# A change to a kernel

A Trainium2 kernel in raw Bass. Each change is traced through the code before it is run; then its result is given, and at the end why.

## The inputs

From the reference program:

~~~python
D_MODEL = 2048
BATCH = 1
SEQ = 256
DEPTH = 1
DEC_BATCH = 8
DEC_SEQ = 1
PAST_LEN = 2048
PAGE_SIZE = 128
EPS = 1e-6
MIX_WIDTH = D_MODEL
GLA_WIDTH = MIX_WIDTH // 2
GDN_WIDTH = MIX_WIDTH - GLA_WIDTH
GLA_HEADS = 4
GLA_DV = GLA_WIDTH // GLA_HEADS
GLA_DK = GLA_DV // 2
GLA_KW = GLA_HEADS * GLA_DK
GLA_GATE_RANK = 16
GLA_GATE_TEMP = 16.0
GDN_HEADS = 8
GDN_DV = GDN_WIDTH // GDN_HEADS
GDN_DK = GDN_DV
GDN_KW = GDN_HEADS * GDN_DK
GDN_VW = GDN_HEADS * GDN_DV
GDN_CONV_DIM = 2 * GDN_KW + GDN_VW
CONV_W = 4
CHUNK = 64
N_MEM = 256
XA_HEADS = 4
XA_HD = D_MODEL // XA_HEADS
D_FF = ((8 * D_MODEL + 767) // 768) * 256
IN_SIZES = (GLA_KW, GLA_KW, GLA_WIDTH, GLA_WIDTH, GLA_GATE_RANK, GDN_CONV_DIM, GDN_VW, GDN_HEADS, GDN_HEADS)
IN_COLS = sum(IN_SIZES)
kernel_name = "hybrid_gla_gdn_memory_decoder"
~~~

The reference program's inputs, by name, type and shape:

~~~text
x_prompt: float32 [1, 256, 2048]
x_sample: float32 [8, 1, 2048]
mem_prompt: float32 [1, 256, 2048]
cache_mem_k: float32 [1, 8, 256, 4, 512]
cache_mem_v: float32 [1, 8, 256, 4, 512]
state_gla: float32 [1, 8, 4, 128, 256]
state_gdn: float32 [1, 8, 8, 128, 128]
state_conv: float32 [1, 8, 3, 3072]
g_mix: float32 [1, 2048]
w_in: float32 [1, 2048, 7200]
gla_w_gate2: float32 [1, 16, 512]
gla_b_gate: float32 [1, 512]
gla_g_out: float32 [1, 256]
gdn_conv_w: float32 [1, 4, 3072]
gdn_a_log: float32 [1, 8]
gdn_dt_bias: float32 [1, 8]
gdn_g_out: float32 [1, 128]
w_out: float32 [1, 2048, 2048]
g_xattn: float32 [1, 2048]
g_mem: float32 [1, 2048]
xa_w_q: float32 [1, 2048, 2048]
xa_w_k: float32 [1, 2048, 2048]
xa_w_v: float32 [1, 2048, 2048]
xa_w_o: float32 [1, 2048, 2048]
g_ffn: float32 [1, 2048]
ffn_w_gate: float32 [1, 2048, 5632]
ffn_w_up: float32 [1, 2048, 5632]
ffn_w_down: float32 [1, 5632, 2048]
g_final: float32 [2048]
~~~

## The kernel

This version passes the check below. Parts that the changes do not touch are left out, as marked.

~~~python
from contextlib import ExitStack
import concourse.bass as bass
from concourse import mybir
F32 = mybir.dt.float32
R32 = mybir.dt.float32r
U32 = mybir.dt.uint32
ACT = mybir.ActivationFunctionType
ALU = mybir.AluOpType
AX_X = mybir.AxisListType.X
ds = bass.ds
P = 128
D = 2048
KT = D // P
T = 256
NB = 8
TT = T + NB
NC = T // P
EPS = 1e-6
GH, GDK, GDV = 4, 128, 256
HB = 8
RANK = 16
CT = 3 * HB
# ... lines 23 to 30 left out
XH, XD = 4, 512
NM = 256
DFF = 5632
HALF_K = DFF // 2 // P
DK_ = HALF_K // 2
GAIN_MIX, GAIN_X, GAIN_MEM, GAIN_FFN, GAIN_FINAL, GAIN_GATE_B, GAIN_GLA, GAIN_GDN = 0, 16, 32, 48, 64, 80, 84, 86
# ... lines 37 to 42 stand in the diff
BOTH = (6, 4)
LAST_U = (6, 7, 4, 5)
UNIT_CREDIT = 2
LO_CREDIT = 4
# ... lines 47 to 53 left out
        self.name, self.slots, self.k, self.s0, self.u0, self.t0 = name, slots, k, s0, u0, t0
        self.down = k == DK_
        self.wide = name in ("mem_k", "mem_v")
        self.loops = slots // 2
        self.narrow = self.down or name == "gu1"
        self.per = 2 if self.down else 4
        self.cols = TT
# ... lines 61 to 72 left out
def build(nc, a, o):
    PH = plan()
    LAST = PH["dn1"]
    with ExitStack() as ctx:
# ... lines 77 to 81 left out
        def place(name, shape, dt, at=None):
            n = 4
            for d in shape[1:]:
                n *= d
            if at is None:
                at = Here.at
                Here.at += (n + 31) // 32 * 32
            return nc.alloc_sbuf_tensor_at(name, shape, dt, offset=at)
        cols = place("cols", [P, 87], F32)
# ... lines 91 to 93 left out
        ones = place("ones", [P, P], F32)
# ... lines 95 to 97 left out
        consts = place("consts", [P, 2], F32)
# ... lines 99 to 108 left out
        raw = place("raw", [P, 2, KT, 256], F32)
        C0 = Here.at
        w_hi = [place(f"w_hi{b}", [P, KT, P], R32) for b in range(2)]
        w_lo = [place(f"w_lo{b}", [P, KT, P], R32) for b in range(2)]
# ... lines 113 to 115 left out
        M0 = Here.at
        cv = place("cv", [P, CT, TT], F32)
        gla = place("gla", [P, 32, TT], F32)
# ... lines 119 to 131 left out
        UNIT = 16 * P * 4
# ... lines 133 to 150 left out
        ges = place("ges", [P, GH, NB], F32, CONVW0)
        gqe = place("gqe", [P, GH * NB, GH * NB], F32, C0)
        grow = place("grow", [GH * NB, GDV], F32, C0 + 4096)
        gkq = place("gkq", [P, GH, NB], F32, G0 + 256)
# ... lines 155 to 163 stand in the diff
        vb = place("vb", [P, 16, P], F32, C0 + 7 * UNIT)
        rlen = place("rlen", [P, 16, TT], F32, B0 - 8 * TT)
# ... lines 166 to 172 stand in the diff
        kbg = place("kbg", [P, HB, P], F32, B0 + 4096)
        nw = place("nw", [P, HB, P], F32, B0 + 8192)
        bs1 = place("bs1", [P, HB, P], F32, B0 + 12288)
# ... lines 176 to 193 stand in the diff
        q = place("q", [P, KT, TT], F32, Q0)
        kT = place("kT", [P, KT, NM], F32, Q0 + 4 * KT * TT)
        vm = place("vm", [P, 2, D], F32, Q0 + 4 * KT * (TT + NM))
        mrows = place("mrows", [P, 2, D], F32, Q0 + 4 * KT * (TT + NM))
        R1 = Q0 + 4 * KT * (TT + NM) + 8 * D
        pick_row = place("pick_row", [P, NB], R32, R1)
        q_hi = place("q_hi", [P, XH, 4, 2, NB], R32, SSQ0)
# ... lines 201 to 224 left out
        ps = ctx.enter_context(nc.psum_tensor("ps", [P, 8, 512], F32))
        W4 = 4
        raw_landed = [sem(f"raw_landed{b}") for b in range(2)]
        hi_split = sem("hi_split")
        lo_split = sem("lo_split")
        units_done = sem("units_done")
        acc_free = sem("acc_free")
# ... lines 232 to 261 left out
        gla_gated = sem("gla_gated")
        o_gated = sem("o_gated")
        o_hi = sem("o_hi")
# ... lines 265 to 312 left out
        def load(sp, ph, i, j):
            s = ph.s0 + 2 * i + j
            r = (ph.s0 + j) % 2
            sp.wait_ge(lo_split, 2 * s + 1)
# ... lines 317 to 326 left out
            elif ph.down:
                k0 = (HALF_K if ph.name == "dn1" else 0) + j * DK_
# ... lines 329 to 335 left out
            for dst, src in parts:
                sp.dma_start(dst, src).then_inc(raw_landed[r], 16)
        def unit_of(ph, i, u):
            s = ph.s0 + u // 2
            return s % 2, 32 * (s // 2 + i + 1), u % 2, (ph.u0 + u) % 2, ph.u0 + 4 * i + u
        def split_hi(act, ph, i, u):
            r, landed, half, b, n = unit_of(ph, i, u)
            act.wait_ge(raw_landed[r], landed)
            act.wait_ge(units_done, n + 1)
            act.activation(w_part(ph, w_hi[b]), raw_part(ph, r, half), ACT.Copy)\
               .then_inc(hi_split, 1)
        def split_lo(dve, ph, i, u):
            r, landed, half, b, n = unit_of(ph, i, u)
            dve.wait_ge(hi_split, n + 1)
            dve.tensor_tensor(w_part(ph, w_lo[b]), raw_part(ph, r, half), w_part(ph, w_hi[b]), ALU.subtract)\
               .then_inc(lo_split, 1)
        def products(pe, ph, i, u, hi, lo, k0=0):
# ... lines 353 to 356 left out
            if first:
                pe.wait_ge(acc_free, t + (3 if ph.narrow else 1))
            pe.wait_ge(lo_split, n + 1 + LO_CREDIT)
            kk = k0 + (DK_ * (u // 2) if ph.down else 0)
            for k in range(ph.k):
                for m, (w, v) in enumerate(((w_lo, hi), (w_hi, lo), (w_hi, hi))):
                    mm = pe.matmul(ps[:, acc(ph, u), 0:ph.cols], w[b][:, k, :], v[:, kk + k, 0:ph.cols],
# ... lines 364 to 369 stand in the diff
            b, n = (ph.u0 + u) % 2, ph.u0 + 4 * g + u
            t = ph.t0 + 2 * g
            if u == 0:
                pe.wait_ge(acc_free, t + 2)
            pe.wait_ge(lo_split, n + 1 + LO_CREDIT)
            hi, lo = wide(w_hi[b][:, :, :]), wide(w_lo[b][:, :, :])
# ... lines 376 to 381 left out
            mm.then_inc(units_done, 1)
# ... lines 383 to 391 left out
        def acc(ph, u):
            return (ph.t0 + (u % 2 if ph.down else u)) % 4
        def phase_pe(pe, ph, hi, lo):
            with pe.Fori(0, ph.loops) as i:
                for u in range(4):
                    products(pe, ph, i, u, hi, lo)
        N = {}
        for name in ("turned scalars prep gla_pre gla_exp gla_lvl gla_scored gla_picked gla_turned "
# ... lines 400 to 406 stand in the diff
                     "gla_eexp gla_la gla_bgate").split():
            N[name] = sem(name)
        def W(eng, name, n):
            eng.wait_ge(N[name], n)
        def tile_wait(eng, ph, i, u):
            eng.wait_ge(units_done, ph.u0 + 4 * i + u + 1 + UNIT_CREDIT)
        def out_of(ph, u):
            return ps[:, acc(ph, u), 0:ph.cols]
        def dve_take(dve):
            R = rstd[:, :]
            def residual(ph, i, u, base, gain):
                n = i * 2 + (u - 2) if ph.down else i * 4 + u
                tile_wait(dve, ph, i, u)
                dve.tensor_tensor(x[:, ds(n, 1), :], x[:, ds(n, 1), :], out_of(ph, u), ALU.add).then_inc(x_ready, 1)
                dve.wait_ge(x_ready, n + base + KT + 1)
                if gain is not None:
                    g = cols[:, ds(n + gain, 1)]
                    dve.tensor_scalar(act_hi[:, ds(n, 1), :], x[:, ds(n, 1), :], g, None, ALU.mult).then_inc(x_split, 1)
                    dve.wait_ge(x_split, n + base + 1)
                    dve.scalar_tensor_tensor(out=act_lo[:, ds(n, 1), :], in0=x[:, ds(n, 1), :], scalar=g,
                                             in1=act_hi[:, ds(n, 1), :], op0=ALU.mult, op1=ALU.subtract)\
                       .then_inc(acc_free, 1)
            def scaled(dst, r):
                def f(ph, i, u):
                    tile_wait(dve, ph, i, u)
                    dve.tensor_tensor(dst[:, ds(i * 4 + u, 1), 0:ph.cols], out_of(ph, u), r, ALU.mult)\
                       .then_inc(acc_free, 1)
                return f
            def gdn(ph, i, u):
# ... lines 436 to 439 left out
                dve.tensor_tensor(pre[:, b, 3:3 + TT], out_of(ph, u), R, ALU.mult).then_inc(acc_free, 1)
                dve.wait_ge(acc_free, ph.t0 + n + 1 + ACC_CREDIT)
# ... lines 442 to 453 left out
            def gate_up(half):
                def f(ph, i, u):
# ... lines 456 to 459 left out
                    if u % 2 == 0:
                        dve.tensor_tensor(g_s[:, b, :], out_of(ph, u), R, ALU.mult).then_inc(acc_free, 1)
                        return
                    dve.tensor_tensor(u_s[:, b, :], out_of(ph, u), R, ALU.mult).then_inc(acc_free, 1)
                    dve.wait_ge(gate_act, c + 1)
                    dve.wait_ge(acc_free, ph.t0 + 4 * i + u + 1 + ACC_CREDIT)
# ... lines 466 to 472 left out
            def down(last):
                def f(ph, i, u):
# ... lines 475 to 479 left out
                    ins.then_inc(acc_free, 1)
# ... lines 481 to 488 left out
        def heads_of(bank):
            return ps[:, bank, :].rearrange("p (u t) -> p u t", u=4)
# ... lines 491 to 494 left out
        def _(sp):
# ... lines 496 to 519 left out
            sp.wait_ge(units_done, PH["w_out"].u0 + UNIT_CREDIT)
# ... lines 521 to 527 left out
            sp.dma_start(new_rows[0:NB, :], gvrow[:, :]).then_inc(new_rows_kept, 16)
            sp.wait_ge(lo_split, PH["w_out"].u0 + LO_CREDIT)
            sp.dma_start(bst[:, :, :, :], a["state_gdn"][0].rearrange("b h k v -> k b h v")).then_inc(N["bst_landed"], 16)
            W(sp, "gla_out", 3)
            sp.dma_start(o["gla_p"][0, 0].rearrange("h k v -> k h v"), gsf[:, :, :]).then_inc(N["state_out"], 16)
# ... lines 533 to 539 stand in the diff
            def rest(name, first):
                ph = PH[name]
                if first:
                    with sp.Fori(1, ph.loops) as i:
# ... lines 544 to 555 left out
            def piece_in(p):
# ... lines 557 to 559 left out
                elif p < EARLY_PIECES + RING:
                    sp.wait_ge(units_done, PH["mem_k"].u0 + UNIT_CREDIT)
# ... lines 562 to 565 left out
                dst, landed, _ = piece_at(p)
# ... lines 567 to 571 left out
                sp.dma_start(dst[:, :, :], part.rearrange("(m p) d -> p m d", p=P)).then_inc(landed, 16)
# ... lines 573 to 609 left out
        def _(pool):
# ... lines 611 to 654 left out
            def taken(ph):
                return lambda n: pool.wait_ge(acc_free, n + ph.t0 + 1 + ACC_CREDIT)
            squares(1, lambda n: pool.wait_ge(x_ready, n + 1), x, TT)
            pool.wait_ge(acc_free, PH["w_out"].t0 + ACC_CREDIT)
# ... lines 659 to 669 left out
            for m in range(2):
                for s in range(2):
                    ins = pool.tensor_copy(sqk[:, m:NB:2, 16 * m + s:16 * m + s + 34 * HB - 33:34],
                                           cv[:, 8 * s:8 * s + 8, T + m:TT:2].rearrange("p h b -> p b h"))
# ... lines 674 to 679 stand in the diff
                                   diag[:, :].unsqueeze(1).broadcast_to([P, 4, P]), ALU.mult).then_inc(N["gdn_bt"], 1)
            W(pool, "y_done", 4 * (SQUARE_LEVELS - 1) + 1)
            for g in range(4):
                v = QK[:, 4 * g:4 * g + 4, :]
                pool.tensor_tensor(v, v, tri[:, :].unsqueeze(1).broadcast_to([P, 4, P]), ALU.mult)\
                    .then_inc(N["gdn_qkm"], 1)
            squares(2, taken(PH["w_out"]), x, TT)
# ... lines 687 to 698 left out
        def _(pe):
            def turn(dst, src):
                return pe.transpose(dst, src, ident[0:src.shape[0], 0:src.shape[0]])
            def sum_squares(k, width):
                pe.wait_ge(ssq_ready, KT * k)
                pe.matmul(ps[:, 7, 0:width], ones[:, :], ssq[:, 0:width], start=True, stop=True).then_inc(sum_ready, 1)
# ... lines 705 to 734 left out
            pe.wait_ge(acc_free, PH["w_out"].t0 + ACC_CREDIT)
# ... lines 736 to 824 left out
            def pairs(g):
                b0 = 4 * (g % 2)
# ... lines 827 to 842 left out
            pe.wait_ge(N["bst_landed"], 16)
# ... lines 844 to 861 left out
            def sample_rows():
# ... lines 863 to 869 left out
                pe.matmul(ps[:, 1, 2 * 64:3 * 64], ones[:, :], skq[:, :, :].rearrange("p b h -> p (b h)"),
                          start=True, stop=True).then_inc(N["gdn_sbc"], 1)
# ... lines 872 to 901 left out
            def both(g):
# ... lines 903 to 905 left out
                b0 = BOTH[g % 2]
# ... lines 907 to 941 left out
            W(pe, "gdn_kbg", 3)
            W(pe, "gdn_qkm", 5)
            for g in range(2):
                for n in range(4):
# ... lines 946 to 987 stand in the diff
                if h:
                    W(pe, "s_dot", (10, 18, 26)[h - 1] - 6 + 1 + 2)
                for d in range(4):
                    mm = turn(ps[0:2 * NB, 6, d * P:(d + 1) * P], q_both[:, h, d, :, :].rearrange("p m b -> p (m b)"))
                mm.then_inc(q_turned, 1)
            def spread_query(n):
                W(pe, "s_dot", n + 1)
                if n in (0, 6, 14, 22):
                    pe.wait_ge(q_kept, (0, 6, 14, 22).index(n) + 1)
# ... lines 997 to 1118 left out
        MX, SUM, REC, MSUM, MRSTD = range(5)
        SCALE = XD ** -0.5
        @block.scalar
        def _(act):
            def split(ph, i, u):
                split_hi(act, ph, i, u)
            def rms(k, width, n):
                act.wait_ge(sum_ready, k)
                act_link(act, act.activation(rstd[:, 0:width], ps[:, 7, 0:width], ACT.Ln, scale=1.0 / n,
                                             bias=consts[:, 0:1]))
                act.activation(rstd[:, 0:width], rstd[:, 0:width], ACT.Exp, scale=-0.5).then_inc(rstd_ready, 1)
            def none(ph, i, u):
# ... lines 1131 to 1143 left out
            def output_gate(t0):
                def f(ph, i, u):
                    act.wait_ge(acc_free, ph.t0 + 4 * i + u + 1 + ACC_CREDIT)
                    v = gla[:, ds(i * 4 + (16 + t0 + u), 1), :]
                    act.activation(v, v, ACT.Silu).then_inc(N["silu_g"], 1)
                return f
            def gate_take(ph, i, u):
                if u % 2 == 0:
                    act.wait_ge(acc_free, ph.t0 + 4 * i + u + 1 + ACC_CREDIT)
# ... lines 1153 to 1201 left out
            def run(name, take, nxt, before=None):
                ph = PH[name]
                with act.Fori(0, ph.loops - 1) as i:
                    for u in range(4):
                        if before is not None:
                            before(i, u)
                        split(ph, i, u + 2) if u < 2 else split(ph, i + 1, u - 2)
                        take(ph, i, u)
                i = ph.loops - 1
                for u in range(4):
                    if before is not None:
                        before(i, u)
                    if u < 2:
                        split(ph, i, u + 2)
                    elif nxt is not None:
                        split(PH[nxt], 0, u - 2)
                    take(ph, i, u)
# ... lines 1219 to 1228 left out
            act.activation(rlen[:, :, :], rlen[:, :, :], ACT.Exp, scale=-0.5).then_inc(N["gdn_ln"], 1)
# ... lines 1230 to 1238 left out
            for g, rows in enumerate((3 * CT, 4 * CT, 4 * CT)):
                act.activation(tails[0:rows, g, :], ps[0:rows, 1, g * P:(g + 1) * P], ACT.Copy).then_inc(N["tails_copied"], 1)
            W(act, "gla_dec", 1)
            act_link(act, act.activation(gaz[:, :, :], gaz[:, :, :], ACT.Exp, scale=-1.0))
            act.activation(sm(SP_), sm(SP_), ACT.Ln, bias=c1).then_inc(N["scalars"], 1)
            act.activation(gaz[:, :, :], gaz[:, :, :], ACT.Ln, bias=c1).then_inc(N["gla_exp"], 1)
            W(act, "gdn_scal", 1)
            act.activation(sm(EG1), sm(GC), ACT.Exp)
            act.activation(sm(KD), sm(GD), ACT.Exp)
            act.activation(sm(EGL), sm(GL), ACT.Exp).then_inc(N["gdn_scal"], 1)
# ... lines 1249 to 1254 stand in the diff
                    W(act, "gla_turned", 1)
                    W(act, "gla_bgate", 1)
                    for c in range(NC):
                        for m in range(2):
                            act.activation(gvt[:, c, m * 512:(m + 1) * 512], ps[:, 4 + 2 * c + m, :], ACT.Copy)\
# ... lines 1260 to 1265 left out
            for m in range(2):
                act.activation(gkdt[:, 4 * m:4 * m + 4, :], heads_of(m), ACT.Copy).then_inc(N["gla_tok"], 1)
            for m in range(2):
                act.activation(gvrow[:, m * 512:(m + 1) * 512], ps[0:NB, 2 + m, :], ACT.Copy).then_inc(N["gla_tok"], 1)
# ... lines 1270 to 1275 left out
            for g in range(4):
                W(act, "gdn_turned", g + 1)
                act.activation(ktok[:, 4 * g:4 * g + 4, :], heads_of(2 * (g % 2)), ACT.Copy).then_inc(N["gdn_ktok"], 1)
            W(act, "gla_smm", NB)
            act.activation(grow[:, :], ps[0:GH * NB, 5, 0:GDV], ACT.Copy).then_inc(rows_copied, 1)
# ... lines 1281 to 1286 left out
            def sum_taken(t):
                W(act, "norm_sum", t + 1)
                act.activation(nsq[:, 2 * t + 1, :], ps[:, 5, 0:TT], ACT.Copy).then_inc(N["norm_rb"], 1)
            decay_exps(0)
            act.wait_ge(gla_done, 1)
            act.activation(nsq, gla[:, 0:8, :], ACT.Square).then_inc(N["norm_sq"], 1)
# ... lines 1293 to 1301 left out
            act.activation(rstd_gla, rstd_gla, ACT.Ln, bias=consts[:, 0:1], scale=1.0 / GDV).then_inc(N["norm_rb"], 1)
            W(act, "norm_rb", GH + 1)
            act.activation(rstd_gla, rstd_gla, ACT.Exp, scale=-0.5).then_inc(N["norm_rb"], 1)
            act.wait_ge(srow_done, 1)
            act.activation(srow[:, :], ps[0:32, 1, :], ACT.Copy).then_inc(rows_copied, 1)
            for n in range(4 * (LEVELS - 2)):
                l, g = 2 + n // 4, n % 4
                W(act, "y_done", n + 1)
                if l <= SQUARE_LEVELS:
                    act.activation(Yc[:, 4 * g:4 * g + 4, :],
                                   ps[:, Y_BANK[n % 3], 0:4 * BW].rearrange("p (u t) -> p u t", u=4), ACT.Copy)\
                       .then_inc(N["y_copied"], 1)
                else:
                    act.activation(Y[:, 4 * g:4 * g + 4, :], heads_of(WHOLE_Y[g]), ACT.Copy).then_inc(N["y_copied"], 1)
                if n == 3:
                    W(act, "gdn_sbc", 1)
# ... lines 1318 to 1360 stand in the diff
                    act_link(act, act.activation(q[:, 8:16, 0:T], mrows[:, c, :].rearrange("p (k t) -> p k t", k=8),
                                                 ACT.Square, accum_out=small[:, MSUM, c:c + 1]))
                act_link(act, act.activation(small[:, MRSTD, 0:2], small[:, MSUM, 0:2], ACT.Ln, scale=1.0 / D,
                                             bias=consts[:, 0:1]))
                act_link(act, act.activation(small[:, MRSTD, 0:2], small[:, MRSTD, 0:2], ACT.Exp, scale=-0.5))
            def keep_rows(g, v):
# ... lines 1367 to 1369 left out
                act.wait_ge(units_done, ph.u0 + 4 * g + 4 + UNIT_CREDIT)
                for c in range(2):
                    act.activation(vm[:, c, g * XD:(g + 1) * XD], ps[:, (ph.t0 + 2 * g + c) % 4, :], ACT.Copy,
                                   scale=small[:, MRSTD, c:c + 1]).then_inc(acc_free, 1)
            def keep_columns(g):
# ... lines 1375 to 1377 left out
                for m in range(2):
                    act.activation(flat(kT[:, 4 * g + 2 * m:4 * g + 2 * m + 2, :]), ps[:, 4 + m, :], ACT.Copy).then_inc(k_kept, 1)
            def exponentials(h):
                W(act, "att_max", h + 1)
                for c in range(NC):
                    ins = act.activation(pr[:, h, c * NM:(c + 1) * NM], ps[:, 4, c * NM:(c + 1) * NM], ACT.Exp, scale=SCALE,
                                         bias=small[:, MX, 2 * h + c:2 * h + c + 1],
                                         accum_out=small[:, SUM, 2 * h + c:2 * h + c + 1])
                ins.then_inc(N["att_exp"], 1)
            def first_values(n):
                dst, landed, count = piece_at(NB * XH + n)
                act.wait_ge(landed, count)
                act.activation(dst[:, 0, :], dst[:, 0, :], ACT.Copy, scale=pT_s[:, 0, n:n + 1]).then_inc(v_first, 1)
            for n in range(3 * KT):
# ... lines 1392 to 1396 left out
                if n in (4, 10, 18, 26):
# ... lines 1398 to 1401 left out
                    act.activation(q_rows[0:2 * NB, h % 2, :], ps[0:2 * NB, 6, :], ACT.Copy).then_inc(q_kept, 1)
# ... lines 1403 to 1408 left out
                if n in (23, 27, 31, 35):
                    h = (n - 23) // 4
                    W(act, "att_pturned", h + 1)
                    act.activation(prT[:, h, 0:2 * T], ps[:, 5, :], ACT.Copy).then_inc(N["att_pT"], 1)
# ... lines 1413 to 1424 left out
            act.activation(orow[:, :], ps[0:NB * XH, 6, :], ACT.Copy).then_inc(rows_copied, 1)
# ... lines 1426 to 1438 left out
        def _(dve):
            scaled, gdn, residual, gate_up, down = dve_take(dve)
            def link(ins):
                dve_link(dve, ins)
            def split(ph, i, u):
                split_lo(dve, ph, i, u)
            def run(name, take, nxt):
                ph = PH[name]
                with dve.Fori(0, ph.loops - 1) as i:
                    for u in range(4):
                        take(ph, i, u)
                        split(ph, i, u + 2) if u < 2 else split(ph, i + 1, u - 2)
                i = ph.loops - 1
                for u in range(4):
                    take(ph, i, u)
                    if u < 2:
                        split(ph, i, u + 2)
                    elif nxt is not None:
                        split(PH[nxt], 0, u - 2)
            def halves_of(k, src, gain, hi, lo, done):
# ... lines 1459 to 1461 left out
                dve.scalar_tensor_tensor(out=lo[:, k, 0:w], in0=src, scalar=g, in1=hi[:, k, 0:w], op0=ALU.mult,
                                         op1=ALU.subtract).then_inc(done, 1)
# ... lines 1464 to 1619 left out
            for g in range(4):
                W(dve, "gdn_turned", g + 1)
                dve.tensor_copy(vb[:, 4 * g:4 * g + 4, :], heads_of(2 * (g % 2) + 1)).then_inc(N["gdn_vb"], 1)
# ... lines 1623 to 1630 left out
            def masks(g):
                W(dve, "gdn_dexp", g + 1)
                b0 = 4 * (g % 2)
# ... lines 1634 to 1654 left out
            def scale_keys(part):
                kt4 = four(ktok[:, :, :])
                if part == 0:
                    W(dve, "gdn_ktok", 4)
                    dve.tensor_tensor(kbg[:, :, :], kt4[:, :, 1, :], sm(EG1)[:, :, 1:2].broadcast_to([P, HB, P]), ALU.mult)\
                       .then_inc(N["gdn_kbg"], 1)
                if part == 1:
                    dve.tensor_tensor(cv[:, 0:HB, P:T], cv[:, 0:HB, P:T], EG[:, :, :], ALU.mult)
                if part >= 2:
                    if part == 2:
                        W(dve, "gdn_kbg", 1)
                    h0 = 4 * (part - 2)
                    dve.tensor_tensor(kt4[:, h0:h0 + 4], kt4[:, h0:h0 + 4],
                                      sm(KDB)[:, h0:h0 + 4, 0:2].unsqueeze(3).broadcast_to([P, 4, 2, P]), ALU.mult)\
                       .then_inc(N["gdn_kbg"], 1)
# ... lines 1670 to 1691 left out
            def sample_sums():
                for m, k in ((0, EG1), (1, BETA)):
                    dve.tensor_tensor(sdiag[:, m, :, :], i8, sm(k)[0:NB, :, 2].unsqueeze(1).broadcast_to([NB, NB, HB]), ALU.mult)
                dve.tensor_tensor(skq[:, :, :], on_samples(cv[:, 0:8, T:TT]), on_samples(cv[:, 8:16, T:TT]), ALU.mult)\
                   .then_inc(N["gdn_sx"], 1)
            def sample_outputs():
# ... lines 1698 to 1700 left out
                dve.tensor_copy(gdk0[:, 1, :].rearrange("p (b h) -> p b h", h=HB), on_samples(cv[:, 8:16, T:TT]))
                prod = sbc[:, 192:320].rearrange("p (n s) -> p s n", s=2)
                rows = [v[:, :, :].rearrange("p b h -> p (b h)") for v in (su, so, skq2)]
                link(dve.tensor_tensor(rows[0], prod[:, 1, :], decay, ALU.mult))
                link(dve.tensor_tensor(su[:, :, :], on_samples(cv[:, 16:24, T:TT]), su[:, :, :], ALU.subtract))
                link(dve.tensor_tensor(rows[0], rows[0], beta, ALU.mult))
                link(dve.tensor_tensor(rows[1], prod[:, 0, :], decay, ALU.mult))
# ... lines 1708 to 1720 stand in the diff
            for n in range(4 * (LEVELS - 2)):
                l, g = 2 + n // 4, n % 4
                W(dve, "tyuy_done", n + 1)
                tm, um = Tm[:, 4 * g:4 * g + 4, :], U[:, 4 * g:4 * g + 4, :]
                mask = b3(levels[:, l, :], 4).bitcast(U32)
                if l <= SQUARE_LEVELS:
                    link(dve.copy_predicated(Tc[:, 4 * g:4 * g + 4, :],
                                             maskc[:, l - 2, :].unsqueeze(1).broadcast_to([P, 4, BW]).bitcast(U32),
                                             ps[:, T_BANK[n % 3], 0:4 * BW].rearrange("p (u t) -> p u t", u=4)))
                    for b in range(P // BW):
                        at = slice(BW * b, BW * b + BW)
                        ins = dve.transpose(U[at, 4 * g:4 * g + 4, at], Tc[at, 4 * g:4 * g + 4, :])
                    if l == SQUARE_LEVELS:
                        link(ins)
                        ins = dve.transpose(units(Tm, g), units(U, g))
                    ins.then_inc(N["inv_ready"], 1)
                elif l == SQUARE_LEVELS + 1:
# ... lines 1738 to 1778 stand in the diff
                W(dve, "m_turned", n + 1 + 2)
                src = ps[:, W4 + u % 2, 0:NM]
                g = cols[:, ds(n + GAIN_MEM, 1)]
                dve.tensor_scalar(ow_hi[:, ds(n, 1), 0:NM], src, g, None, ALU.mult).then_inc(N["m_ready"], 1)
                W(dve, "m_ready", n + 1)
                dve.scalar_tensor_tensor(out=ow_lo[:, ds(n, 1), 0:NM], in0=src, scalar=g, in1=ow_hi[:, ds(n, 1), 0:NM],
                                         op0=ALU.mult, op1=ALU.subtract).then_inc(m_taken, 1)
# ... lines 1786 to 1789 left out
            def halve_query(h):
                dve.wait_ge(acc_free, PH["x_q"].t0 + 4 * h + 4 + ACC_CREDIT)
                of_samples = q[:, 4 * h:4 * h + 4, T:TT]
                link(dve.tensor_copy(q_hi[:, h, :, 0, :], of_samples))
                dve.tensor_tensor(q_both[:, h, :, 1, :], of_samples, q_hi[:, h, :, 0, :], ALU.subtract).then_inc(q_halved, 1)
            def sample_scores(n):
                h, b = n // NB, n % NB
                src, landed, count = piece_at(n)
                W(dve, "s_qb", n + 1)
                dve.wait_ge(landed, count)
# ... lines 1800 to 1850 left out
            for j in range(KT):
# ... lines 1852 to 1856 left out
                dve.tensor_tensor(ow_lo[:, j, 0:T], src, ow_hi[:, j, 0:T], ALU.subtract).then_inc(N["att_oe"], 1)
# ... lines 1858 to 1862 left out
            dve.tensor_tensor(by_head(ow_lo[:, :, T:TT]), src, by_head(ow_hi[:, :, T:TT]), ALU.subtract).then_inc(N["s_oe"], 1)
# ... lines 1864 to 1923 left out
    arrays, ins, outs = {}, {}, {}
# ... lines 1925 to 1927 left out
        ins[name] = nc.dram_tensor(f"in_{name}_dram", v.shape, _mybir.dt.from_np(v.dtype), kind="ExternalInput").ap()
# ... lines 1929 to 1933 left out
~~~

## The check

Each version is built for the chip and then run in the instruction-level simulator with its race detector on. The run must end, and the outputs must be finite and agree with the reference within bounds. A version can fail by a data race, a semaphore race, a deadlock, NaN or inf, wrong values, a read of memory that it has not written, or a refusal by the build. The simulator fills memory that was never written with NaN and refuses most reads of bytes that still belong to an earlier tile. The race detector takes semaphore waits and drains, with what follows from them, as order. Queue order serves between TensorE's matmuls and transposes, except in the row-tile case below; on another engine it does not order a compute instruction's write after an earlier compute instruction's read, whatever the distance. It also counts as data races, when nothing orders them, two engines on one PSUM bank and 32-partition quadrant, reads included; two matmuls from different row tiles of one tiling mode into one bank and quadrant; and two Pool instructions in which different Q7 cores both read or both write the same 16 partitions, the cores being counted from each operand's start partition. A wait on an engine's compute instruction covers its earlier compute instructions. Most reads of SBUF or PSUM bytes last written under another tensor's name are refused, padding included.

## Change 1, to the kernel above

~~~diff
--- before.py
+++ after.py
@@ -37,6 +37,7 @@
 LEVELS = 8
 SQUARE_LEVELS = 5
 BW = 32
+HALF_ORDER = (0, 2, 1, 3)
 Y_BANK = (0, 2, 3)
 T_BANK = (5, 4, 6)
 WHOLE_Y = (1, 2, 3, 0)
@@ -155,9 +156,9 @@
         gks = place("gks", [P, GH, NB], F32, CONVW0 + 128)
         gel = place("gel", [P, GH, 1], F32, G0 + 512)
         got = place("got", [P, 8, NB], F32, G0 + 544)
-        U = place("U", [P, 16, P], F32, C0)
-        Tm = place("Tm", [P, 16, P], F32, C0 + UNIT)
-        Y = place("Y", [P, 16, P], F32, C0 + 2 * UNIT)
+        U = place("U", [P, 16, P], F32, C0 + 2 * UNIT)
+        Tm = place("Tm", [P, 16, P], F32, C0)
+        Y = place("Y", [P, 16, P], F32, C0 + 3 * UNIT)
         Lt = place("Lt", [P, 16, P], F32, C0 + 4 * UNIT)
         QK = place("QK", [P, 16, P], F32, C0 + 5 * UNIT)
         ktok = place("ktok", [P, 16, P], F32, C0 + 6 * UNIT)
@@ -166,7 +167,7 @@
         bst = place("bst", [P, NB, HB, P], F32, RAW0)
         maskc = place("maskc", [P, 4, BW], F32, SQ0)
         diag = place("diag", [P, P], F32, SQ0 + 512)
-        Ld = place("Ld", [P, 16, P], F32, C0 + UNIT)
+        Ld = place("Ld", [P, 16, P], F32, C0)
         Yc = place("Yc", [P, 16, BW], F32, B0 + 8192)
         Tc = place("Tc", [P, 16, BW], F32, B0 + 10240)
         EG = place("EG", [P, HB, P], F32, B0)
@@ -176,18 +177,23 @@
         uu = place("uu", [P, 16, P], F32, S0)
         bsf = place("bsf", [P, HB, P], F32, B0)
         urow = place("urow", [HB * NB, P], F32, B0 + 4096)
-        sbc = place("sbc", [P, 320], F32, C0 + 3 * UNIT)
+        sbc = place("sbc", [P, 320], F32, C0 + UNIT + 5120)
         sdiag = place("sdiag", [NB, 2, NB, HB], F32, C0 + 8 * UNIT)
         skq = place("skq", [P, NB, HB], F32, C0 + 8 * UNIT + 512)
         su = place("su", [P, NB, HB], F32, C0 + 8 * UNIT)
         gdk0 = place("gdk0", [P, 2, NB * HB], F32, C0 + 8 * UNIT + 256)
         gdk = place("gdk", [P, 2, NB * HB], F32, M0 + 83456 + 64)
-        so = place("so", [P, NB, HB], F32, C0 + 3 * UNIT + 2048)
-        skq2 = place("skq2", [P, NB, HB], F32, C0 + 3 * UNIT + 2560)
+        so = place("so", [P, NB, HB], F32, C0 + UNIT + 7168)
+        skq2 = place("skq2", [P, NB, HB], F32, C0 + UNIT + 7680)
         srow = place("srow", [32, 4 * P], F32, B0 + 6144)
         sqk = cv[:, 16:24, 0:T]
         nsq = gla[:, 8:16, :]
         osq = cv[:, 8:16, :]
+        TILE = 4 * TT
+        oa_hi = place("oa_hi", [P, KT // 2, TT], R32, M0 + 32 * TILE)
+        oa_lo = place("oa_lo", [P, KT // 2, TT], R32, M0 + 24 * TILE)
+        ob_hi = place("ob_hi", [P, KT // 2, TT], R32, M0 + 8 * TILE)
+        ob_lo = place("ob_lo", [P, KT // 2, TT], R32, M0 + 16 * TILE)
         ow_hi = place("ow_hi", [P, KT, TT], R32, M0)
         ow_lo = place("ow_lo", [P, KT, TT], R32, M0 + 4 * KT * TT)
         Q0 = M0 + 8 * KT * TT
@@ -364,6 +370,51 @@
                                    start=first and k == 0 and m == 0,
                                    stop=last and k == ph.k - 1 and m == 2)
             mm.then_inc(units_done, 1)
+        def half_split_hi(act, u, h):
+            ph = PH["w_out"]
+            r, landed, half, b, n = unit_of(ph, 0, u)
+            k0 = 8 * (u // 2)
+            act.wait_ge(raw_landed[r], landed)
+            if h:
+                W(act, "half_done", HALF_ORDER.index(u) + 1)
+            act.activation(w_hi[b][:, k0:k0 + 8, :], raw[:, r, 8 * h:8 * h + 8, half * P:half * P + P], ACT.Copy)\
+               .then_inc(hi_split if h else N["half_hi"], 1)
+        def half_split_lo(dve, u, h):
+            ph = PH["w_out"]
+            r, landed, half, b, n = unit_of(ph, 0, u)
+            k0 = 8 * (u // 2)
+            if h:
+                dve.wait_ge(hi_split, n + 1)
+            else:
+                W(dve, "half_hi", HALF_ORDER.index(u) + 1)
+            dve.tensor_tensor(w_lo[b][:, k0:k0 + 8, :], raw[:, r, 8 * h:8 * h + 8, half * P:half * P + P],
+                              w_hi[b][:, k0:k0 + 8, :], ALU.subtract).then_inc(lo_split if h else N["half_lo"], 1)
+        def half_products(pe, u, h, k_from=0, k_to=8):
+            ph = PH["w_out"]
+            b, n, k0 = (ph.u0 + u) % 2, ph.u0 + u, 8 * (u // 2)
+            hi, lo = (ob_hi, ob_lo) if h else (oa_hi, oa_lo)
+            if k_from == 0:
+                if h:
+                    pe.wait_ge(lo_split, n + 1 + LO_CREDIT)
+                else:
+                    W(pe, "half_lo", HALF_ORDER.index(u) + 1)
+            for k in range(k_from, k_to):
+                for m, (w, v) in enumerate(((w_lo, hi), (w_hi, lo), (w_hi, hi))):
+                    mm = pe.matmul(ps[:, acc(ph, u), 0:TT], w[b][:, k0 + k, :], v[:, k, :],
+                                   start=h == 0 and k == 0 and m == 0, stop=h == 1 and k == 7 and m == 2)
+            if k_to == 8:
+                mm.then_inc(units_done if h else N["half_done"], 1)
+        def out_products(pe, i, u):
+            ph = PH["w_out"]
+            b, n = (ph.u0 + u) % 2, ph.u0 + 4 * i + u
+            pe.wait_ge(acc_free, ph.t0 + 4 * i + u + 1)
+            pe.wait_ge(lo_split, n + 1 + LO_CREDIT)
+            for k in range(KT):
+                hi, lo = (ob_hi, ob_lo) if k >= 8 else (oa_hi, oa_lo)
+                for m, (w, v) in enumerate(((w_lo, hi), (w_hi, lo), (w_hi, hi))):
+                    mm = pe.matmul(ps[:, acc(ph, u), 0:TT], w[b][:, k, :], v[:, k % 8, :],
+                                   start=k == 0 and m == 0, stop=k == KT - 1 and m == 2)
+            mm.then_inc(units_done, 1)
         def rows_wait(eng, v, g):
             eng.wait_ge(acc_free, PH["mem_v" if v else "mem_k"].t0 + 2 * g + 2 + ACC_CREDIT)
         def wide_products(pe, ph, g, u):
@@ -400,7 +451,7 @@
                      "gla_tok gla_mm gla_out gla_s gla_smm sstate_landed state_out gla_dec gla_qe "
                      "gdn_sq gdn_sum gdn_ln gdn_normed gdn_turned gdn_ktok gdn_vb gdn_g gdn_gcol gdn_scal "
                      "gdn_pair gdn_dmin gdn_dexp gdn_lt gdn_qkm gdn_bt y_done y_copied tyuy_done inv_ready "
-                     "gdn_kbg gdn_f1 gdn_e1 gdn_f2 gdn_e2 gdn_f3 gdn_e3 gdn_f4 gdn_e4 bst_landed gdn_sx gdn_sbc gdn_sval "
+                     "gdn_kbg gdn_f gdn_e gdn_out half_hi half_lo half_done o_mixed bst_landed gdn_sx gdn_sbc gdn_sval "
                      "gdn_ub gdn_u norm_sq norm_sum norm_rb silu_g o_ready tails_copied "
                      "m_turned m_ready att_qk att_max att_exp att_norm att_pturned att_pT att_o att_oe "
                      "k_out s_qb s_dot s_st s_sm s_exp s_pn s_ptt s_pT s_o s_oe y_norm y_turned y_copied_act y_copied_dve "
@@ -533,7 +584,7 @@
             sp.wait_ge(srow_done, 1)
             for j in range(2):
                 load(sp, PH["w_out"], 0, j)
-            W(sp, "gdn_e4", 4)
+            W(sp, "gdn_out", 4)
             sp.dma_start(o["gdn_p"][0, 0].rearrange("h k v -> k h v"), bsf[:, :, :]).then_inc(N["state_out"], 16)
             W(sp, "gdn_ub", 1)
             sp.dma_start(new_rows[NB:2 * NB, :].rearrange("b (h d) -> (b h) d", d=P), urow[:, :]).then_inc(new_rows_kept, 16)
@@ -674,6 +725,10 @@
             ins.then_inc(columns_ready, 1)
             W(pool, "norm_sq", 1)
             pool.tensor_tensor(nsq[:, 0:8:2, :], nsq[:, 0:8:2, :], nsq[:, 1:8:2, :], ALU.add).then_inc(N["gdn_qkm"], 1)
+            W(pool, "silu_g", 19)
+            for m in range(2):
+                v = gla[:, 16 + 4 * m:20 + 4 * m, :]
+                pool.tensor_tensor(v, v, gla[:, 4 * m:4 * m + 4, :], ALU.mult).then_inc(N["o_mixed"], 1)
             for g in range(4):
                 W(pool, "gdn_lt", g + 1)
                 pool.tensor_tensor(Ld[:, 4 * g:4 * g + 4, :], Lt[:, 4 * g:4 * g + 4, :],
@@ -946,42 +1001,57 @@
                     h = 4 * g + n
                     pe.matmul(unit_ps(g, n), kbg[:, h, :], U[:, 2 * h + 1, :], start=True, stop=True)
                     mm = pe.matmul(unit_ps(2 + g, n), U[:, 2 * h, :], vb[:, 2 * h, :], start=True, stop=True)
-                mm.then_inc(N["gdn_f1"], 1)
+                mm.then_inc(N["gdn_f"], 1)
             for g in range(2):
-                W(pe, "gdn_e1", g + 1)
+                W(pe, "gdn_e", g + 1)
                 for n in range(4):
                     h = 4 * g + n
                     pe.matmul(unit_ps(4 + g, n), ktok[:, 2 * h, :], uu[:, 2 * h, :], start=True, stop=True)
                     mm = pe.matmul(unit_ps(6 + g, n), uu[:, 2 * h, :], QK[:, 2 * h, :], start=True, stop=True)
-                mm.then_inc(N["gdn_f2"], 1)
+                mm.then_inc(N["gdn_f"], 1)
             for g in range(2):
-                W(pe, "gdn_e2", g + 1)
+                W(pe, "gdn_e", g + 3)
                 for n in range(4):
                     h = 4 * g + n
                     pe.matmul(unit_ps(g, n), U[:, 2 * h + 1, :], vb[:, 2 * h + 1, :], start=True, stop=False)
                     mm = pe.matmul(unit_ps(g, n), nw[:, h, :], bs1[:, h, :], start=False, stop=True)
-                mm.then_inc(N["gdn_f3"], 1)
+                mm.then_inc(N["gdn_f"], 1)
             W(pe, "gdn_sval", 1)
             turn(ps[0:NB * HB, 2, 0:P], su[:, :, :].rearrange("p b h -> p (b h)")).then_inc(N["gdn_u"], 1)
             for g in range(2):
-                W(pe, "gdn_e3", g + 1)
+                W(pe, "gdn_e", g + 5)
                 for n in range(4):
                     h = 4 * g + n
                     pe.matmul(unit_ps(4 + g, n), bs1[:, h, :], cv[:, h, P:T], start=True, stop=False)
                     pe.matmul(unit_ps(4 + g, n), uu[:, 2 * h + 1, :], QK[:, 2 * h + 1, :], start=False, stop=True)
                     mm = pe.matmul(unit_ps(6 + g, n), ktok[:, 2 * h + 1, :], uu[:, 2 * h + 1, :], start=True, stop=True)
-                mm.then_inc(N["gdn_f4"], 1)
-            for g in range(2):
+                mm.then_inc(N["gdn_f"], 1)
+            def head_sums(g):
+                ph = PH["w_out"]
                 W(pe, "norm_sq", g + 2)
-                b0 = 4 * g
+                banks = (acc(ph, 2), acc(ph, 3)) if g == 0 else (4, 5)
                 for t in range(4):
-                    pe.matmul(ps[:, b0 + t // 2, (t % 2) * T:(t % 2 + 1) * T], ones[:, :], osq[:, 4 * g + t, 0:T],
-                              start=True, stop=True)
-                mm = pe.matmul(ps[:, 2 + g, 0:32], ones[:, :], osq[:, 4 * g:4 * g + 4, T:TT],
-                               start=True, stop=True)
+                    mm = pe.matmul(ps[:, banks[t // 2], (t % 2) * T:(t % 2 + 1) * T], ones[:, :], osq[:, 4 * g + t, 0:T],
+                                   start=True, stop=True)
+                if g == 1:
+                    mm = pe.matmul(ps[:, 6, 0:64], ones[:, :], osq[:, :, T:TT], start=True, stop=True)
                 mm.then_inc(N["norm_sum"], 1)
+            W(pe, "o_ready", 2)
+            W(pe, "gdn_ub", 1)
+            head_sums(0)
+            half_products(pe, 0, 0, 0, 4)
+            head_sums(1)
+            half_products(pe, 0, 0, 4, 8)
+            W(pe, "norm_rb", GH + 2 + 1)
+            half_products(pe, 2, 0)
+            half_products(pe, 1, 0)
+            half_products(pe, 3, 0)
             W(pe, "o_ready", 4)
-            phase_pe(pe, PH["w_out"], ow_hi, ow_lo)
+            for u in range(4):
+                half_products(pe, u, 1)
+            with pe.Fori(1, PH["w_out"].loops) as i:
+                for u in range(4):
+                    out_products(pe, i, u)
             pe.wait_ge(acc_free, PH["x_q"].t0 + ACC_CREDIT)
             def turn_query(h):
                 pe.wait_ge(q_halved, h + 1 + 1)
@@ -1249,6 +1319,13 @@
             W(act, "gla_la", 1)
             act.activation(ges[:, :, :], gz[:, :, T:TT], ACT.Exp).then_inc(N["gla_bgate"], 1)
             for l in range(1, LEVELS):
+                if l == 4:
+                    W(act, "silu_g", 16)
+                    for e in range(2):
+                        v = gla[:, 16 + e:24:2, :]
+                        act.activation(v, v, ACT.Copy, scale=cols[:, GAIN_GLA + e:GAIN_GLA + e + 1]).then_inc(N["silu_g"], 1)
+                    v = gla[:, 24:32, :]
+                    act.activation(v, v, ACT.Copy, scale=cols[:, GAIN_GDN:GAIN_GDN + 1]).then_inc(N["silu_g"], 1)
                 W(act, "gla_dec", l + 1)
                 act.activation(gE[l % 2][:, :, :], gE[l % 2][:, :, :], ACT.Exp).then_inc(N["gla_exp"], 1)
                 if l == 2:
@@ -1318,43 +1395,62 @@
                     act.activation(sbc[:, :], ps[:, 1, 0:320], ACT.Copy).then_inc(sx_copied, 1)
             W(act, "norm_rb", GH + 2)
             act.wait_ge(N["state_out"], 16)
+            def gated_hi(m):
+                act.wait_ge(gla_gated, 2 * m + 2)
+                act.activation(oa_hi[:, 4 * m:4 * m + 4, :], gla[:, 16 + 4 * m:20 + 4 * m, :], ACT.Copy).then_inc(o_hi, 1)
             for g in range(2):
-                W(act, "gdn_f1", g + 1)
+                W(act, "gdn_f", g + 1)
                 act.activation(nw[:, 4 * g:4 * g + 4, :], heads_of(g), ACT.Copy, scale=-1.0)
-                act.activation(uu[:, 8 * g:8 * g + 8:2, :], heads_of(2 + g), ACT.Copy).then_inc(N["gdn_e1"], 1)
+                act.activation(uu[:, 8 * g:8 * g + 8:2, :], heads_of(2 + g), ACT.Copy).then_inc(N["gdn_e"], 1)
+            gated_hi(0)
             for g in range(2):
-                W(act, "gdn_f2", g + 1)
+                W(act, "gdn_f", g + 3)
                 act.activation(bs1[:, 4 * g:4 * g + 4, :], heads_of(4 + g), ACT.Copy)
-                act.activation(cv[:, 4 * g:4 * g + 4, 0:P], heads_of(6 + g), ACT.Copy).then_inc(N["gdn_e2"], 1)
+                act.activation(cv[:, 4 * g:4 * g + 4, 0:P], heads_of(6 + g), ACT.Copy).then_inc(N["gdn_e"], 1)
+            gated_hi(1)
+            W(act, "gdn_sval", 1)
+            half_split_hi(act, 0, 0)
+            half_split_hi(act, 2, 0)
             for g in range(2):
-                W(act, "gdn_f3", g + 1)
-                act.activation(uu[:, 8 * g + 1:8 * g + 8:2, :], heads_of(g), ACT.Copy).then_inc(N["gdn_e3"], 1)
+                W(act, "gdn_f", g + 5)
+                act.activation(uu[:, 8 * g + 1:8 * g + 8:2, :], heads_of(g), ACT.Copy).then_inc(N["gdn_e"], 1)
             W(act, "gdn_u", 1)
             act.activation(urow[:, :], ps[0:NB * HB, 2, 0:P], ACT.Copy).then_inc(N["gdn_ub"], 1)
-            split(PH["w_out"], 0, 0)
-            W(act, "gdn_sval", 1)
+            half_split_hi(act, 1, 0)
+            half_split_hi(act, 3, 0)
             for g in range(2):
-                W(act, "gdn_e4", 2 * g + 1)
+                W(act, "gdn_out", 2 * g + 1)
                 act.activation(osq[:, 4 * g:4 * g + 4, :], cv[:, 4 * g:4 * g + 4, :], ACT.Square).then_inc(N["norm_sq"], 1)
-            split(PH["w_out"], 0, 1)
             for g in range(2):
                 W(act, "norm_sum", GH + g + 1)
+                banks = (acc(PH["w_out"], 2), acc(PH["w_out"], 3)) if g == 0 else (4, 5)
                 for t in range(2):
-                    act.activation(osq[:, 4 * g + 2 * t:4 * g + 2 * t + 2, 0:T],
-                                   ps[:, 4 * g + t, :].rearrange("p (h t) -> p h t", h=2), ACT.Ln,
-                                   bias=consts[:, 0:1], scale=1.0 / P)
-                act.activation(osq[:, 4 * g:4 * g + 4, T:TT], ps[:, 2 + g, 0:32].rearrange("p (h b) -> p h b", h=4),
-                               ACT.Ln, bias=consts[:, 0:1], scale=1.0 / P).then_inc(N["norm_rb"], 1)
+                    ins = act.activation(osq[:, 4 * g + 2 * t:4 * g + 2 * t + 2, 0:T],
+                                         ps[:, banks[t], :].rearrange("p (h t) -> p h t", h=2), ACT.Ln,
+                                         bias=consts[:, 0:1], scale=1.0 / P)
+                if g == 1:
+                    ins = act.activation(osq[:, :, T:TT], ps[:, 6, 0:64].rearrange("p (h b) -> p h b", h=8),
+                                         ACT.Ln, bias=consts[:, 0:1], scale=1.0 / P)
+                ins.then_inc(N["norm_rb"], 1)
             W(act, "norm_rb", GH + 2 + 2)
             for g in range(2):
                 act.activation(osq[:, 4 * g:4 * g + 4, :], osq[:, 4 * g:4 * g + 4, :], ACT.Exp, scale=-0.5)\
                    .then_inc(N["norm_rb"], 1)
-            act.wait_ge(gla_gated, 4)
+            half_split_hi(act, 0, 1)
             for g in range(2):
                 act.wait_ge(o_gated, g + 1)
-                for c in (g, 2 + g):
-                    act.activation(ow_hi[:, 4 * c:4 * c + 4, :], gla[:, 16 + 4 * c:20 + 4 * c, :], ACT.Copy).then_inc(o_hi, 1)
-            run("w_out", none, "x_q")
+                act.activation(ob_hi[:, 4 * g:4 * g + 4, :], gla[:, 24 + 4 * g:28 + 4 * g, :], ACT.Copy).then_inc(o_hi, 1)
+            for u in range(1, 4):
+                half_split_hi(act, u, 1)
+            ph = PH["w_out"]
+            split(ph, 1, 0)
+            split(ph, 1, 1)
+            with act.Fori(1, ph.loops - 1) as i:
+                for u in range(4):
+                    split(ph, i, u + 2) if u < 2 else split(ph, i + 1, u - 2)
+            i = ph.loops - 1
+            for u in range(4):
+                split(ph, i, u + 2) if u < 2 else split(PH["x_q"], 0, u - 2)
             def memory_rstd():
                 act.wait_ge(mrows_landed, 16)
                 for c in range(NC):
@@ -1708,13 +1804,12 @@
                 link(dve.tensor_tensor(rows[2], rows[0], dots, ALU.mult))
                 dve.tensor_tensor(on_samples(cv[:, 0:8, T:TT]), so[:, :, :], skq2[:, :, :], ALU.add).then_inc(N["gdn_sval"], 1)
             def gla_gate(p):
-                for j in (2 * p, 2 * p + 1):
-                    ins = dve.scalar_tensor_tensor(out=gla[:, j, :], in0=gla[:, j, :],
-                                                   scalar=cols[:, GAIN_GLA + j % 2:GAIN_GLA + j % 2 + 1], in1=nsq[:, 2 * p + 1, :],
-                                                   op0=ALU.mult, op1=ALU.mult)
-                link(ins)
+                if p == 0:
+                    W(dve, "norm_rb", GH + 2)
+                    W(dve, "o_mixed", 2)
                 v = gla[:, 16 + 2 * p:18 + 2 * p, :]
-                dve.tensor_tensor(v, v, gla[:, 2 * p:2 * p + 2, :], ALU.mult).then_inc(gla_gated, 1)
+                dve.tensor_tensor(v, v, nsq[:, 2 * p + 1:2 * p + 2, :].broadcast_to([P, 2, TT]), ALU.mult)\
+                   .then_inc(gla_gated, 1)
             def units(v, g):
                 return v[:, 4 * g:4 * g + 4, :].rearrange("p n t -> p (n t)")
             sample_sums()
@@ -1738,41 +1833,60 @@
                     b0 = BOTH[g % 2]
                     dve.copy_predicated(tm, b3(levels[:, 0, :], 4).bitcast(U32), heads_of(b0))
                     dve.copy_predicated(um, mask, heads_of(b0 + 1)).then_inc(N["inv_ready"], 1)
-                    if g >= 2:
-                        scale_keys(g - 2)
+                    scale_keys(g - 2) if g >= 2 else gla_gate(g)
                 else:
                     dve.copy_predicated(um, mask, heads_of(LAST_U[g])).then_inc(N["inv_ready"], 1)
-                    if g < 2:
-                        scale_keys(g + 2)
+                    scale_keys(g + 2) if g < 2 else gla_gate(g)
             sample_outputs()
-            W(dve, "norm_rb", GH + 2)
-            W(dve, "silu_g", 16)
-            for p in range(GH):
-                gla_gate(p)
+            for m in range(2):
+                dve.wait_ge(o_hi, m + 1)
+                dve.tensor_tensor(oa_lo[:, 4 * m:4 * m + 4, :], gla[:, 16 + 4 * m:20 + 4 * m, :],
+                                  oa_hi[:, 4 * m:4 * m + 4, :], ALU.subtract).then_inc(N["o_ready"], 1)
+            half_split_lo(dve, 0, 0)
+            half_split_lo(dve, 2, 0)
+            W(dve, "gdn_f", 6)
+            half_split_lo(dve, 1, 0)
             for g in range(2):
-                W(dve, "gdn_f4", g + 1)
-                dve.tensor_copy(cv[:, 4 * g:4 * g + 4, P:T], heads_of(4 + g)).then_inc(N["gdn_e4"], 1)
+                W(dve, "gdn_f", g + 7)
+                dve.tensor_copy(cv[:, 4 * g:4 * g + 4, P:T], heads_of(4 + g)).then_inc(N["gdn_out"], 1)
                 link(dve.tensor_tensor(bsf[:, 4 * g:4 * g + 4, :], bs1[:, 4 * g:4 * g + 4, :],
                                        sm(EGL)[:, 4 * g:4 * g + 4, 1:2].broadcast_to([P, 4, P]), ALU.mult))
                 dve.tensor_tensor(bsf[:, 4 * g:4 * g + 4, :], bsf[:, 4 * g:4 * g + 4, :], heads_of(6 + g), ALU.add)\
-                   .then_inc(N["gdn_e4"], 1)
+                   .then_inc(N["gdn_out"], 1)
+            half_split_lo(dve, 3, 0)
+            W(dve, "gdn_out", 3)
+            for g in range(2):
+                v = gla[:, 24 + 4 * g:28 + 4 * g, :]
+                dve.tensor_tensor(v, v, cv[:, 4 * g:4 * g + 4, :], ALU.mult).then_inc(N["o_mixed"], 1)
             dve.tensor_copy(gdk[:, :, :], gdk0[:, :, :])
-            split(PH["w_out"], 0, 0)
             for g in range(2):
                 W(dve, "norm_rb", GH + 2 + 2 + g + 1)
-                for j in range(4 * g, 4 * g + 4):
-                    ins = dve.scalar_tensor_tensor(out=cv[:, j, :], in0=cv[:, j, :], scalar=cols[:, GAIN_GDN:GAIN_GDN + 1],
-                                                   in1=osq[:, j, :], op0=ALU.mult, op1=ALU.mult)
-                link(ins)
+                W(dve, "o_mixed", 2 + g + 1)
                 v = gla[:, 24 + 4 * g:28 + 4 * g, :]
-                dve.tensor_tensor(v, v, cv[:, 4 * g:4 * g + 4, :], ALU.mult).then_inc(o_gated, 1)
-            for n, c in enumerate((0, 2, 1, 3)):
-                dve.wait_ge(o_hi, n + 1)
-                dve.tensor_tensor(ow_lo[:, 4 * c:4 * c + 4, :], gla[:, 16 + 4 * c:20 + 4 * c, :], ow_hi[:, 4 * c:4 * c + 4, :],
-                                  ALU.subtract).then_inc(N["o_ready"], 1)
-            split(PH["w_out"], 0, 1)
+                dve.tensor_tensor(v, v, osq[:, 4 * g:4 * g + 4, :], ALU.mult).then_inc(o_gated, 1)
+            half_split_lo(dve, 0, 1)
+            for g in range(2):
+                dve.wait_ge(o_hi, 2 + g + 1)
+                dve.tensor_tensor(ob_lo[:, 4 * g:4 * g + 4, :], gla[:, 24 + 4 * g:28 + 4 * g, :],
+                                  ob_hi[:, 4 * g:4 * g + 4, :], ALU.subtract).then_inc(N["o_ready"], 1)
+            for u in range(1, 4):
+                half_split_lo(dve, u, 1)
             dve.wait_ge(x_ready, KT)
-            run("w_out", lambda ph, i, u: residual(ph, i, u, 0, GAIN_X), "x_q")
+            ph = PH["w_out"]
+            def out_taken(i, u):
+                residual(ph, i, u, 0, GAIN_X)
+            for u in range(4):
+                out_taken(0, u)
+                if u >= 2:
+                    split(ph, 1, u - 2)
+            with dve.Fori(1, ph.loops - 1) as i:
+                for u in range(4):
+                    out_taken(i, u)
+                    split(ph, i, u + 2) if u < 2 else split(ph, i + 1, u - 2)
+            i = ph.loops - 1
+            for u in range(4):
+                out_taken(i, u)
+                split(ph, i, u + 2) if u < 2 else split(PH["x_q"], 0, u - 2)
             queries = scaled(q, rstd[:, :])
             def query_and_memory(ph, i, u):
                 n = i * 4 + u
~~~

### Trace

1. The diff, in order.
   - `HALF_ORDER` is new.
   - `U`, `Tm`/`Ld`, `Y`, `sbc`, `so` and `skq2` move inside the four weight units at `C0`.
   - `oa_hi`, `oa_lo`, `ob_hi` and `ob_lo` alias `gla` and `cv`.
   - New helpers `half_split_hi`, `half_split_lo`, `half_products` and `out_products`.
   - Semaphores: `gdn_f`, `gdn_e` and `gdn_out` replace eight names; `half_hi`, `half_lo`, `half_done` and `o_mixed` are new.
   - SP waits on `gdn_out`. Pool multiplies GLA output into the gate. PE gets `head_sums` and half products. ACT scales the gates and splits halves. DVE gets a shorter `gla_gate`, the gating moves, and the `w_out` loop is opened.

2. Map. UNIT is 8192, so `w_hi[0]`, `w_hi[1]`, `w_lo[0]`, `w_lo[1]` stand at C0 + 0, 1, 2, 3 UNIT. Now Tm/Ld lie in `w_hi[0]`, sbc/so/skq2 in `w_hi[1]`, U in `w_lo[0]` and Y in `w_lo[1]`. The small tensors take 5120..6400, 7168..7680 and 7680..7936 of their unit, so they are disjoint and inside it.

3. Which b has unit 0? `load` waits `lo_split >= 2*s + 1` to reuse the slot of s-2. Its last unit is n = u0 + 2(s-s0-2) + 1, giving count n+1+4. Equality needs u0 = 2*s0 - 1, so u0 is odd. Units 0 and 2 use b=1, units 1 and 3 use b=0. `k0 = 8*(u//2)` gives 0 and 2 separate halves of b=1, and likewise 1 and 3.

4. Can the first half splits destroy live data? ACT writes `w_hi[1]` (0 and 2) after `gdn_sval`, which follows DVE's reads of sbc, so and skq2. DVE writes `w_lo[1]` over Y after `o_hi >= 2`, which ACT gives after `gdn_f >= 4`, past PE's last use of Y. `w_lo[0]` lies over U, read by PE through `gdn_f` 6. `W(dve, "gdn_f", 6)` stands before `half_split_lo(dve, 1, 0)`. ACT writes `w_hi[0]` over Tm after `gdn_u`. All are ordered.

5. Does Ld at C0 hit `gqe` (4096 bytes) and `grow` (the next 1024)? Pool writes Ld after `norm_sq >= 1`, which ACT gives after `gla_done`, squaring all TT columns. The sample columns come from rows copied into `grow`; the producing lines are left out, but their completion fits that wait. What else used C0+2*UNIT before U's first write is left out.

6. oa_hi: with TILE = 1056, M0+32*TILE is `gla[8:16]`, that is nsq. `gated_hi(0)` writes tiles 0..3 after `gla_gated >= 2`; gates 0 and 1 have then read nsq 1 and 3. `gated_hi(1)` needs 4, after reads of 5 and 7. oa_lo is `gla[0:8]`, last read by Pool; `W(dve, "o_mixed", 2)` precedes it. ob_hi is osq, written after `o_gated >= g+1`, when DVE has read that half. ob_lo is `cv[16:24]`, whose sample read precedes `gdn_sval`, carried back to DVE through ACT's `o_hi`. Closed.

7. Gate arithmetic. ACT gives `silu_g` 17, 18 and 19 after its own wait for 16. Even tiles take GAIN_GLA, odd ones GAIN_GLA+1, as `j % 2` did. Pool waits 19 and `norm_sq` 1, so both operands are final. `gla_gate(0)` waits `norm_rb` 6 = GH+2, given by ACT before its y loop. Calls at levels 6 and 7 are g = 0,1 then 2,3: four gates. GDN: `gdn_out >= 3` covers both cv copies, columns 0:P come through `gdn_e` and `gdn_f`, and T:TT is DVE's own write, carried back by `gdn_sval` through PE. The product is the same as before, reordered.

8. `o_mixed` has two incrementers. Pool makes 1 and 2; DVE has waited for 2 before making 3 and 4. DVE's later waits for 3 and 4 can only be met by its own. No semaphore race. `gdn_f` runs 1..8 on PE, `gdn_e` 1..6 on ACT, `gdn_out` 1..4 on DVE; the offsets +1, +3, +5, +7 match, and ACT's `2*g+1` matches the cv copies.

9. PSUM. `head_sums(0)` and the half products need banks 0..3 free: `gdn_ub >= 1` follows ACT's reads of 0, 1 and 2, and bank 3 was read before `gdn_e` 2. `head_sums(0)` uses acc(2) and acc(3); unit 2 starts there after `norm_rb >= GH+3`, ACT's Ln of group 0. `head_sums(1)` uses 4, 5 and 6 after `norm_sq` 3, hence `gdn_out` 3: the DVE reads of 4, 5 and 6 are over, and the pending one is bank 7. The sample sums take 8*8 = 64 columns, matching the `(h b)` view with h=8. ACT's Ln for g=0 leaves T:TT alone while PE reads it.

10. Accumulation. The Trainium skill's PSUM page says a start clears the written bits of the bank in the quadrants covered. Each unit has its own bank and starts only at h=0, k=0, m=0. The head sums in acc(2) and acc(3) precede that start, so h=1 adds onto a whole partial sum.

11. Half order. ACT, DVE and PE all run h=0 as 0, 2, 1, 3, so `index(u)+1` gives 1, 2, 3, 4 for `half_hi`, `half_lo` and `half_done`. For h=1 all run 0, 1, 2, 3, matching `hi_split`, `lo_split` and `units_done` in n order. ACT overwrites a half after `half_done`; DVE follows through `hi_split`. The SP reload of slot s0+2 waits u0+6, the value after unit 1's h=1 subtraction: both halves have been read.

12. Deadlock? ACT: f1..f4, gates, sval, splits 0 and 2, f5/f6, urow, splits 1 and 3, squares. DVE: sval, `o_hi` 1 and 2, subtractions 0 and 2, f6, subtraction 1, f7/f8, subtraction 3. PE f7 needs `gdn_sval` and `gdn_e` 5. PE `o_ready` 2 and `gdn_ub` come before `head_sums`; ACT Ln, then Exp, then half (0,1) needs `half_done` 1, which PE gives after `norm_sq` 3. DVE `o_gated` needs Exp only. `o_ready` 4 needs `o_hi` 4, with no PE input beyond `half_done` 1. No cycle.

13. Main loop. Split (1,0), n=u0+4, waits `units_done >= n+1`, meaning unit n-2 = u0+2 is done, so `w_hi[1]` is free. DVE takes 0, 1, 2, splits (1,0), takes 3, splits (1,1). PE (1,0) needs `acc_free` t0+5, tile 0 taken. Middle trip i=2: (2,2) follows unit (2,0). Last trip i=3 splits (3,2), (3,3), then x_q 0 and 1. Counts hold. q later covers oa_hi, but each q write waits for an x_q unit, behind all w_out matmuls. ACT's scratch `q[8:16]` is `gla[16:24]`, finished by then.

14. Operands. The ACT scale is a `[P, 1]` column, Pool touches SBUF only, the broadcast is a DVE input, and the new operands start on partition 0. Names: each w, oa and ob half is written before PE reads it.

15. No fault found. The riskiest access is DVE's `w_lo[0]` write over U, closed by `W(dve, "gdn_f", 6)`. What stays open is the hidden earlier use of C0+2*UNIT. The forecast is a pass.

Verdict before the run: it passes the check (chance of passing: 84 in 100).

### Result

The version passed the check. It also gave the right result on a Trainium2 chip.

## Why change 1 passed

A near version failed with a data race:

~~~text
RaceCondition: Single-core race (core 0)
WRITE(w_lo1_67) without proper synchronization with prior op READ(U_109) which is PE instruction #3400, but this WRITE is only synchronized with PE instructions through #3399.
Prior Instruction I-2949 :  PE Matmult wait:S[gdn_e]>=3 out=[dt.float32@ps_set:[[4096, 128], [1, 128]]] in=[dt.float32@vb_115_set+128:[[2048, 128], [1, 128]], dt.float32@U_109_set+128:[[2048, 128], [1, 128]]] start_tensor_calc=True stop_tensor_calc=False tile_size=(128, 128) tile_position=(0, 0) 
[cut]
~~~

From that version to this one:

~~~diff
--- before.py
+++ after.py
@@ -157,7 +157,7 @@
         gel = place("gel", [P, GH, 1], F32, G0 + 512)
         got = place("got", [P, 8, NB], F32, G0 + 544)
-        U = place("U", [P, 16, P], F32, C0 + 3 * UNIT)
-        Tm = place("Tm", [P, 16, P], F32, C0 + UNIT)
-        Y = place("Y", [P, 16, P], F32, C0 + 2 * UNIT)
+        U = place("U", [P, 16, P], F32, C0 + 2 * UNIT)
+        Tm = place("Tm", [P, 16, P], F32, C0)
+        Y = place("Y", [P, 16, P], F32, C0 + 3 * UNIT)
         Lt = place("Lt", [P, 16, P], F32, C0 + 4 * UNIT)
         QK = place("QK", [P, 16, P], F32, C0 + 5 * UNIT)
@@ -168,5 +168,5 @@
         maskc = place("maskc", [P, 4, BW], F32, SQ0)
         diag = place("diag", [P, P], F32, SQ0 + 512)
-        Ld = place("Ld", [P, 16, P], F32, C0 + UNIT)
+        Ld = place("Ld", [P, 16, P], F32, C0)
         Yc = place("Yc", [P, 16, BW], F32, B0 + 8192)
         Tc = place("Tc", [P, 16, BW], F32, B0 + 10240)
@@ -178,5 +178,5 @@
         bsf = place("bsf", [P, HB, P], F32, B0)
         urow = place("urow", [HB * NB, P], F32, B0 + 4096)
-        sbc = place("sbc", [P, 320], F32, C0 + 5120)
+        sbc = place("sbc", [P, 320], F32, C0 + UNIT + 5120)
         sdiag = place("sdiag", [NB, 2, NB, HB], F32, C0 + 8 * UNIT)
         skq = place("skq", [P, NB, HB], F32, C0 + 8 * UNIT + 512)
@@ -184,6 +184,6 @@
         gdk0 = place("gdk0", [P, 2, NB * HB], F32, C0 + 8 * UNIT + 256)
         gdk = place("gdk", [P, 2, NB * HB], F32, M0 + 83456 + 64)
-        so = place("so", [P, NB, HB], F32, C0 + 7168)
-        skq2 = place("skq2", [P, NB, HB], F32, C0 + 7680)
+        so = place("so", [P, NB, HB], F32, C0 + UNIT + 7168)
+        skq2 = place("skq2", [P, NB, HB], F32, C0 + UNIT + 7680)
         srow = place("srow", [32, 4 * P], F32, B0 + 6144)
         sqk = cv[:, 16:24, 0:T]
~~~

The tightest place is DVE's first half splits, which write weight buffers while PE still reads `U`. With `UNIT` buffers in the order `w_hi[0]`, `w_hi[1]`, `w_lo[0]`, `w_lo[1]`, this version puts `U` at `C0 + 2 * UNIT`, which is `w_lo[0]`, and `Y` over `w_lo[1]`. DVE runs `half_split_lo(dve, 0, 0)` and `(dve, 2, 0)` into `w_lo[1]`, having waited for `o_hi` 2 and for `half_hi` 1 and 2. ACT gives all of these after `gdn_f` 4 and before it waits for `gdn_f` 5, so `Y` is dead, but the matmuls on `U[:, 2 * h + 1, :]` that bring `gdn_f` to 5 and 6 may still be running. `W(dve, "gdn_f", 6)`, before `half_split_lo(dve, 1, 0)`, covers those, and that is the first of these splits to write `w_lo[0]`. Its wait for `half_hi` 3 covers them too, since ACT gives that count after its own waits for `gdn_f` 5 and 6.

The near version had `U` at `C0 + 3 * UNIT`, which is `w_lo[1]`. Its message names the write of `w_lo1` against a PE matmul reading `U` behind `gdn_e>=3`, the first of the group that ends in `gdn_f` 5, and says that the write is ordered only through the PE instruction before it. The hunk moves `U` under a buffer whose first new DVE write stands behind waits that reach `gdn_f` 6. The rule comes from the message and the check: a write needs a wait that reaches the earlier reader on another engine.

The trace in hindsight. The forecast was right. Step 4 decided it: it orders the first half splits against PE's reads of `U`, the reads that the near version's message names.

False: step 2, "7168..7680"; `so` has 8*8*4 = 256 bytes and ends at 7424, still disjoint. Step 12, "no PE input beyond `half_done` 1"; the Ln calls also wait for PE's `norm_sum` 5 and 6, both of which PE gives before `half_done` 1. Step 12, "`o_gated` needs Exp only"; DVE also waits for `o_mixed` 3 and 4, its own earlier increments. No cycle follows.

Step 5 rested on left-out lines that make the sample columns from `grow` and left-out users of `C0 + 2 * UNIT`; step 3 assumed that the reload wait is exact. The pass shows no race or wrong value from either in the simulator, and the chip's result was right.

To carry over. When work is moved earlier into a buffer that aliases a live tensor, find for each physical buffer its first new write and the last read of the tensor under it on another engine, and check that the writer's waits reach that read and not merely the group before it.
